# A change to a kernel

A Trainium2 kernel in Tile for eight cores. Each change is traced through the code before it is run; then its result is given, and at the end why.

## The inputs

From the reference program:

~~~python
D_MODEL = 2048
BATCH = 1
SEQ = 256
DEPTH = 1
CHUNK = 64
HEAD_DIM = 128
EPS = 1e-6
A_HEADS = D_MODEL // HEAD_DIM
A_LEFT_CHUNKS = 8
A_BAND = (A_LEFT_CHUNKS + 1) * CHUNK
A_MAX_REL = 128
A_WIDTH = A_HEADS * HEAD_DIM
B_HEADS = D_MODEL // (2 * HEAD_DIM)
B_QK_WIDTH = B_HEADS * 2 * HEAD_DIM
B_V_WIDTH = B_HEADS * 2 * HEAD_DIM
Q_BLOCK = 128
C_WIDTH = D_MODEL
C_GROUPS = 16
CONV_K = 3
N_BRANCH = 3
D_FF = 4 * D_MODEL
IN_COLS = 3 * A_WIDTH + 2 * B_QK_WIDTH + B_V_WIDTH + 3 * C_WIDTH
kernel_name = "chunk_causal_hybrid_gated_trunk"
_drawn_inputs = setup_float32
def setup_float32(seed: int = 0) -> dict:
    key = jax.random.key(0)
    ks = jax.random.split(key, 24)
    f32 = jnp.float32
    def nrm(k, shape, scale):
        return jax.random.normal(k, shape, f32) * scale
    D = D_MODEL
    return {
        "x": nrm(ks[0], (BATCH, SEQ, D), 1.0),
        "norm1_g": 1.0 + nrm(ks[1], (DEPTH, D), 0.02),
        "w_in": nrm(ks[2], (DEPTH, D, IN_COLS), D ** -0.5),
        "w_gate": nrm(ks[3], (DEPTH, D, N_BRANCH * D), D ** -0.5),
        "b_gate": nrm(ks[4], (DEPTH, N_BRANCH * D), 0.01),
        "a_qn_g": 1.0 + nrm(ks[5], (DEPTH, HEAD_DIM), 0.02),
        "a_kn_g": 1.0 + nrm(ks[6], (DEPTH, HEAD_DIM), 0.02),
        "a_rel_bias": nrm(ks[7], (DEPTH, A_HEADS, 2 * A_MAX_REL + 1), 0.1),
        "b_qn_g": 1.0 + nrm(ks[8], (DEPTH, HEAD_DIM), 0.02),
        "b_kn_g": 1.0 + nrm(ks[9], (DEPTH, HEAD_DIM), 0.02),
        "b_lq1": nrm(ks[10], (DEPTH, HEAD_DIM), 0.1),
        "b_lk1": nrm(ks[11], (DEPTH, HEAD_DIM), 0.1),
        "b_lq2": nrm(ks[12], (DEPTH, HEAD_DIM), 0.1),
        "b_lk2": nrm(ks[13], (DEPTH, HEAD_DIM), 0.1),
        "b_subln_g": 1.0 + nrm(ks[14], (DEPTH, 2 * HEAD_DIM), 0.02),
        "c_conv_w": nrm(ks[15], (DEPTH, CONV_K, C_WIDTH), CONV_K ** -0.5),
        "w_o": nrm(ks[16], (DEPTH, D, D), D ** -0.5),
        "norm2_g": 1.0 + nrm(ks[17], (DEPTH, D), 0.02),
        "w_mlp1": nrm(ks[18], (DEPTH, D, D_FF), D ** -0.5),
        "w_mlp2": nrm(ks[19], (DEPTH, D_FF, D), D_FF ** -0.5),
    }
def setup_float32(seed=0):
    import zlib
    import numpy as np
    out = dict(_drawn_inputs(seed))
    spreads = {}
    factors = {'b_gate': 8.0,
     'a_qn_g': 8.0,
     'a_kn_g': 8.0,
     'a_rel_bias': 8.0,
     'b_qn_g': 6.439,
     'b_kn_g': 6.013,
     'b_subln_g': 7.569,
     'norm2_g': 3.45}
    for name, (base, spread) in spreads.items():
        noise = np.random.default_rng([zlib.crc32(name.encode()), seed]).standard_normal(out[name].shape)
        drawn = base * np.exp(spread * noise) if base else spread * noise
        out[name] = __import__('jax').numpy.asarray(drawn.astype(out[name].dtype))
    for name, factor in factors.items():
        out[name] = (out[name] * factor).astype(out[name].dtype)
    return out
def setup_inputs():
    return {k: jnp.asarray(v).astype(jnp.bfloat16) for k, v in setup_float32(0).items()}
~~~

## The kernel

This version passes the check below.

~~~python
import concourse.bass as bass
import concourse.tile as tile
from concourse import mybir
BF = mybir.dt.bfloat16
F16 = mybir.dt.float16
F32 = mybir.dt.float32
AF = mybir.ActivationFunctionType
OP = mybir.AluOpType
PE = mybir.EngineType.PE
X = mybir.AxisListType.X
EPS = 1e-6
GROUP = [list(range(8))]
AX = ("core_a", "core_b", "hbm")
def input_shard_spec():
    return {
        "a_rel_bias": (None, AX, None),
        "c_conv_w": (None, None, AX),
        "w_o": (None, None, AX),
        "norm2_g": (None, AX),
        "w_mlp1": (None, None, AX),
        "w_mlp2": (None, None, AX),
    }
def kernel(tc, ins, outs):
    nc = tc.nc
    V, S, G, T, D = nc.vector, nc.scalar, nc.gpsimd, nc.tensor, nc.sync
    out = outs[0]
    x = ins["x"][0]
    w_in = ins["w_in"][0]
    w_gate = ins["w_gate"][0]
    ext = nc.dram_tensor("rel_ext", [2, 384], BF, kind="Internal")
    from contextlib import ExitStack
    with ExitStack() as es:
        E = es.enter_context
        big = E(tc.tile_pool(name="big", bufs=1))
        sb = E(tc.tile_pool(name="sb", bufs=1))
        wk = E(tc.tile_pool(name="wk", bufs=2))
        ps = E(tc.psum_pool(name="ps", bufs=1))
        KB = 1024
        wA = big.tile([128, 16, 4, 256], BF, name="wA", offset=0)
        wB = big.tile([128, 16, 4, 256], BF, name="wB", offset=32 * KB)
        wG = big.tile([128, 2, 16, 256], BF, name="wG", offset=64 * KB)
        wC = big.tile([128, 2, 16, 256], BF, name="wC", offset=80 * KB)
        og = {(h, c): big.tile([128, 8, n], BF, name=f"og{h}{c}", offset=(96 + o) * KB)
              for h, c, n, o in ((0, 0, 256, 0), (1, 0, 128, 4), (1, 128, 128, 6))}
        hg = [[big.tile([128, 8, 4, 128], BF, name=f"hg{h}{j}", offset=(104 + 16 * h + 8 * j) * KB) for j in range(2)]
              for h in range(2)]
        xs = big.tile([128, 2, 1024], BF, name="xs", offset=136 * KB)
        xown = sb.tile([128, 2, 128], BF, name="xown")
        mixg = [sb.tile([128, 8, 2, 128], BF, name=f"mixg{h}") for h in range(2)]
        x1g = [sb.tile([128, 8, 2, 128], BF, name=f"x1g{h}") for h in range(2)]
        statg = sb.tile([128, 8, 2], F32, name="statg")
        statx = sb.tile([128, 8, 2], F32, name="statx")
        ident = sb.tile([128, 128], BF, name="ident")
        identf = sb.tile([128, 128], F32, name="identf")
        onesb = sb.tile([128, 128], BF, name="onesb")
        mask = sb.tile([128, 128], F32, name="mask")
        epsq = sb.tile([128, 1], F32, name="epsq")
        xv = x.rearrange("(h p) c -> p h c", p=128)
        stage = sb.tile([34, 128], BF, name="stage")
        V.memset(onesb[:], 1.0)
        G.memset(ident[:], 1.0)
        G.affine_select(ident[:], ident[:], [[-1, 128]], OP.is_equal, 0.0, base=0, channel_multiplier=1)
        V.memset(epsq[:], 128.0 * EPS)
        mhalf = sb.tile([128, 1], F32, name="mhalf")
        V.memset(mhalf[:], -0.5)
        S.preload_act_table_set("natural_log_exp_and_others")
        pid = nc.partition_id([mybir.EngineType.SP, mybir.EngineType.Pool])
        c0 = pid * 256
        wiv = w_in.rearrange("(k p) (s c) -> p k s c", p=128, s=9)
        wgv = w_gate.rearrange("(k p) (s c) -> p k s c", p=128, s=3)
        mine = bass.ds(c0, 256)
        def load_vx(k):
            D.dma_start(out=wA[:, k, 0:3], in_=wiv[:, k].rearrange("p (t s) c -> p t s c", s=3)[:, :, 2, mine])
        def load_cg(k, n):
            D.dma_start(out=wA[:, k:k + n, 3], in_=wiv[:, k:k + n, 7, mine])
        S.dma_start(out=xs[:, :, 0:256], in_=xv[:, :, 0:256])
        S.dma_start(out=stage[0:16, :], in_=ins["norm1_g"][0].rearrange("(k p) -> k p", p=128))
        S.dma_start(out=xs[:, :, 256:512], in_=xv[:, :, 256:512])
        load_vx(0)
        G.dma_start(out=xown[:], in_=xv[:, :, bass.ds(pid * 128 + 1024, 128)])
        for k in range(1, 16):
            if k == 3:
                D.dma_start(out=xs[:, :, 512:1024], in_=xv[:, :, 512:1024])
            load_vx(k)
            if k == 7:
                load_cg(0, 4)
                load_cg(4, 4)
        load_cg(8, 8)
        for i, s in ((2, 3), (3, 4), (0, 0), (1, 1)):
            for q in range(2):
                D.dma_start(out=wB[:, 8 * q:8 * q + 8, i], in_=wiv[:, 8 * q:8 * q + 8, s, mine])
        for t, i, src, s in ((wC, 1, wiv, 6), (wC, 0, wgv, 2), (wG, 0, wgv, 0), (wG, 1, wgv, 1)):
            for q in range(2):
                D.dma_start(out=t[:, i, 8 * q:8 * q + 8], in_=src[:, 8 * q:8 * q + 8, s, mine])
        def pace(d, after):
            if after is not None:
                tc.add_manual_dep(d.ins, after.ins.name, mybir.DependencyInfo(
                    mybir.DependencyClass.Sync, mybir.DependencyReason.DATA), reason="pace")
        def small_inputs():
            bgv = ins["b_gate"][0].rearrange("(s c) -> s c", s=3)
            G.dma_start(out=stage[16:18, :], in_=ins["norm2_g"][0].rearrange("(k p) -> k p", p=128))
            G.dma_start(out=stage[18:24, :], in_=ins["c_conv_w"][0].rearrange("j (a p) -> (j a) p", p=128))
            G.dma_start(out=stage[24:26, :], in_=bgv[2, mine].rearrange("(a p) -> a p", p=128))
            for i, nm in enumerate(["a_qn_g", "a_kn_g", "b_qn_g", "b_kn_g", "b_lq1", "b_lk1", "b_lq2", "b_lk2"]):
                G.dma_start(out=stage[26 + i:27 + i, :], in_=ins[nm][:, :])
            rb = ins["a_rel_bias"]
            rrow = sb.tile([2, 384], BF, name="rrow")
            G.dma_start(out=rrow[:, 0:257], in_=rb[0])
            bgab = sb.tile([128, 2, 256], BF, name="bgab")
            G.dma_start(out=bgab[:], in_=bgv[0:2, mine].unsqueeze(0).broadcast_to([128, 2, 256]))
            subg = sb.tile([128, 256], BF, name="subg")
            G.dma_start(out=subg[:], in_=ins["b_subln_g"][0:1, :].broadcast_to([128, 256]))
            G.tensor_copy(rrow[:, 257:384], rrow[:, 256:257].to_broadcast([2, 127]))
            G.dma_start(out=ext[:, :], in_=rrow[:])
            hk = sb.tile([128, 2, 2, 128], BF, name="hk")
            for j in range(2):
                G.dma_start(out=hk[:, j], in_=bass.AP(ext, 1 + 128 * j, [[1, 128], [384, 2], [1, 128]]))
            return bgab, subg, hk
        G.tensor_copy(identf[:], ident[:])
        G.memset(mask[:], 0.0)
        G.memset(mask[0:64, 64:128], -1e30)
        xT = big.tile([128, 16, 256], BF, name="xT", offset=152 * KB)
        xg = big.tile([128, 16, 256], BF, name="xg", offset=144 * KB)
        def acc(nm, shape=None, dt=F32):
            return ps.tile(shape or [128, 512], dt, name=nm, tag="acc", bufs=6)
        def trt(nm, shape, dt=BF):
            return ps.tile(shape, dt, name=nm, tag="tr", bufs=2)
        E(tc.manual_schedule(engines={PE}))
        first = ExitStack()
        cc = first.enter_context(tc.collective(
            replica_groups=GROUP,
            shared_outs=[xT[:, 8:16], statx[:]] + [t[:] for t in mixg + x1g + [statg] + hg[0] + hg[1] + list(og.values())],
            sems=13,
        ))
        warm = ps.tile([128, 512], F32, name="warm", tag="acc", bufs=6)
        for i in range(20):
            T.matmul(warm[:, 0:128], onesb[:], onesb[:], start=True, stop=True)
        cols = sb.tile([128, 34], F32, name="cols")
        def g1_cols():
            tg = acc("tg", [128, 16], BF)
            T.transpose(tg[:], stage[0:16, :], ident[0:16, 0:16])
            V.tensor_copy(cols[:, 0:16], tg[:])
        ssq = sb.tile([128, 2, 2], F32, name="ssq")
        sso = sb.tile([128, 2], F32, name="sso")
        def order(a, b):
            tc.add_manual_dep(a.ins, b.ins.name, mybir.DependencyInfo(
                mybir.DependencyClass.NoSync, mybir.DependencyReason.DATA), reason="order")
        def x_piece(k0, n=4):
            tr = trt("xtr", [128, n, 256])
            for kk in range(n):
                for h in range(2):
                    c = (k0 + kk) * 128
                    T.transpose(tr[:, kk, h * 128:h * 128 + 128], xs[:, h, c:c + 128], ident[:])
            if not k0:
                g1_cols()
            for kk in range(n):
                V.tensor_scalar(xg[:, k0 + kk, :], tr[:, kk, :], cols[:, k0 + kk:k0 + kk + 1], None, OP.mult)
            cps.append(S.activation(xT[:, k0:k0 + n], tr[:], AF.Copy))
        cps, own = [], []
        def x_stat(q):
            for h in range(2):
                junk = wk.tile([128, 512], BF, name="junk", bufs=1)
                sq = S.activation(junk[:], xs[:, h, q * 512:q * 512 + 512], AF.Square, accum_out=ssq[:, h, q:q + 1])
                order(sq, own[-1])
        def x_share():
            tr = trt("xtr", [128, 2, 128])
            for h in range(2):
                T.transpose(tr[:, h], xown[:, h], ident[:])
            for h in range(2):
                junk = wk.tile([128, 128], BF, name="junko", bufs=1)
                own.append(S.activation(junk[:], xown[:, h], AF.Square, accum_out=sso[:, h:h + 1]))
                order(own[-1], cps[1])
            xoT = sb.tile([128, 2, 128], BF, name="xoT")
            V.tensor_copy(xoT[:], tr[:])
            sem = cc.sems[12]
            i1 = cc.remote_dma_broadcast_einops(
                xT[:, 8:16], xoT[:].rearrange("p a f -> p (a f)"), remote_sem=sem, repeat="R p f -> S p R f")
            i2 = cc.remote_dma_broadcast_einops(statx[:], sso[:], remote_sem=sem, repeat="R p a -> S p R a")
            res = small_inputs()
            cc.wait_inc(sem, i1 + i2, acquire=[xT[:, 8:16], statx[:]])
            for k in range(8, 16):
                V.tensor_scalar(xg[:, k, :], xT[:, k, :], cols[:, k:k + 1], None, OP.mult)
            return res
        pv = [acc(f"pv{h}", [128, 2, 256]) for h in range(2)]
        pxc = acc("pxc", [128, 2, 256])
        pcg = acc("pcg", [128, 2, 256])
        def cg_half(j):
            for k in range(8 * j, 8 * j + 8):
                for b in range(2):
                    T.matmul(pcg[:, b], wA[:, k, 3, b * 128:b * 128 + 128], xg[:, k, :],
                             start=k == 0 and b == 0, stop=k == 15 and b == 1)
        x_piece(0, 2)
        x_piece(2, 2)
        for i in range(1):
            T.matmul(warm[:, 0:128], onesb[:], onesb[:], start=True, stop=True)
        for k in range(16):
            st, sp = k == 0, k == 15
            for h in range(2):
                T.matmul(pv[h][:], xg[:, k, h * 128:h * 128 + 128], wA[:, k, 0:2], start=st, stop=sp)
            for b in range(2):
                T.matmul(pxc[:, b], wA[:, k, 2, b * 128:b * 128 + 128], xg[:, k, :],
                         start=st and b == 0, stop=sp and b == 1)
            if k == 7:
                cg_half(0)
            if k == 2:
                x_piece(4)
            if k == 3:
                bgab, subg, hk = x_share()
                x_stat(0)
                x_stat(1)
            if k == 10:
                ms = sb.tile([128, 2], F32, name="ms")
                mso = sb.tile([128, 2], F32, name="mso")
                V.reduce_sum(ms[:], ssq[:], axis=X)
                V.reduce_sum(mso[:], statx[:].rearrange("p r h -> p h r"), axis=X)
                V.tensor_tensor(ms[:], ms[:], mso[:], OP.add)
                r1 = sb.tile([128, 2], F32, name="r1")
                V.tensor_scalar(r1[:], ms[:], 1.0 / 2048, EPS, OP.mult, OP.add)
                S.activation(r1[:], r1[:], AF.Ln)
                S.activation(r1[:], r1[:], AF.Exp, scale=-0.5)
                pR = trt("pR", [128, 2, 128], F32)
                dg = big.tile([128, 2, 128], F32, name="dg", offset=136 * KB)
                dgh = big.tile([128, 2, 128], BF, name="dgh", offset=137 * KB)
                dgl = big.tile([128, 2, 128], BF, name="dgl", offset=137 * KB + 512)
                for h in range(2):
                    V.tensor_scalar(dg[:, h], identf[:], r1[:, h:h + 1], None, OP.mult)
                V.tensor_copy(dgh[:], dg[:])
                V.tensor_tensor(dgl[:], dg[:], dgh[:], OP.subtract)
                T.matmul(pR[:], onesb[:], dgh[:], start=True, stop=False)
                T.matmul(pR[:], onesb[:], dgl[:], start=False, stop=True)
                R1 = sb.tile([128, 256], F32, name="R1")
                S.activation(R1[:], pR[:].rearrange("p a b -> p (a b)"), AF.Copy)
                R2 = sb.tile([128, 256], F32, name="R2")
                G.tensor_tensor(R2[:], R1[:], R1[:], OP.mult)
                xh = big.tile([128, 16, 256], F16, name="xh", offset=136 * KB)
                for k2 in range(16):
                    V.scalar_tensor_tensor(xh[:, k2], xT[:, k2], cols[:, k2:k2 + 1], R1[:], OP.mult, OP.mult)
            if k == 12:
                ts = trt("ts", [128, 34])
                T.transpose(ts[:], stage[:, :], ident[0:34, 0:34])
                V.tensor_copy(cols[:, 16:34], ts[:, 16:34])
            if k == 14:
                gqk = sb.tile([128, 4], F32, name="gqk")
                V.tensor_scalar(gqk[:], cols[:, 26:30], 128.0 ** 0.25, None, OP.mult)
                g2h = sb.tile([128, 2], F32, name="g2h")
                V.tensor_scalar(g2h[:], cols[:, 16:18], 0.5, None, OP.mult)
                nbc = sb.tile([128, 2], F32, name="nbc")
                V.tensor_scalar(nbc[:], cols[:, 24:26], 0.5, None, OP.mult)
        cg_half(1)
        lp = sb.tile([128, 2], F32, name="lp")
        lph = sb.tile([128, 2], BF, name="lph")
        lpl = sb.tile([128, 2], BF, name="lpl")
        for i in range(2):
            V.tensor_tensor(lp[:, i:i + 1], cols[:, 30 + 2 * i:31 + 2 * i], cols[:, 31 + 2 * i:32 + 2 * i], OP.mult)
        V.tensor_copy(lph[:], lp[:])
        V.tensor_tensor(lpl[:], lp[:], lph[:], OP.subtract)
        xo = sb.tile([128, 2, 256], BF, name="xo")
        G.tensor_copy(xo[:], xT[:, bass.ds(pid * 2, 2), :])
        wo = big.tile([128, 16, 256], BF, name="wo", offset=152 * KB)
        wov = ins["w_o"][0].rearrange("(k p) c -> p k c", p=128)
        for k in range(0, 16, 8):
            D.dma_start(out=wo[:, k:k + 8], in_=wov[:, k:k + 8])
        xog = sb.tile([128, 2, 256], BF, name="xog")
        for b in range(2):
            G.tensor_scalar(xog[:, b], xo[:, b], cols[:, 16 + b:17 + b], None, OP.mult)
        subg8 = sb.tile([128, 256], F32, name="subg8")
        G.tensor_scalar(subg8[:], subg[:], 0.8, None, OP.mult)
        vt = [sb.tile([128, 2, 256], BF, name=f"vt{h}") for h in range(2)]
        for h in range(2):
            S.activation(vt[h][:], pv[h][:], AF.Copy, scale=r1[:, h:h + 1])
        def bc2(t):
            return t[:].unsqueeze(1).broadcast_to([128, 2, 256])
        u = big.tile([128, 2, 258], F32, name="u", offset=0)
        G.memset(u[:, :, 0:2], 0.0)
        cgs = big.tile([128, 2, 256], F32, name="cgs", offset=3 * KB)
        V.tensor_tensor(cgs[:], pcg[:], bc2(R2), OP.mult)
        V.tensor_tensor(u[:, :, 2:258], cgs[:], pxc[:], OP.mult)
        yc = big.tile([128, 2, 256], F32, name="yc", offset=5 * KB)
        for b in range(2):
            w = lambda j: cols[:, 18 + 2 * j + b:19 + 2 * j + b]
            V.tensor_scalar(yc[:, b], u[:, b, 2:258], w(2), None, OP.mult)
            V.scalar_tensor_tensor(yc[:, b], u[:, b, 1:257], w(1), yc[:, b], OP.mult, OP.add)
            V.scalar_tensor_tensor(yc[:, b], u[:, b, 0:256], w(0), yc[:, b], OP.mult, OP.add)
        HALF = [slice(0, 128), slice(128, 256)]
        FULL = slice(0, 256)
        qkn = [big.tile([128, 2, 256], F16, name=f"qkn{i}", offset=(144 + i) * KB) for i in range(4)]
        pqk, sqs = {}, {}
        def fB(k, sec, b):
            return wB[:, k, sec, b * 128:b * 128 + 128]
        def fC(k, sec, b):
            return wC[:, sec, k, b * 128:b * 128 + 128]
        def chan(pt, w, sec, b, sl, mid={}):
            for k in range(16):
                if k in mid:
                    mid[k]()
                T.matmul(pt[:, b, sl], w(k, sec, b), xh[:, k, sl], start=k == 0, stop=k == 15)
        def qk_proj(i, mid=None):
            pqk[i] = acc(f"pqk{i}", [128, 2, 256])
            chan(pqk[i], fB, i, 0, FULL)
            if mid:
                mid()
            chan(pqk[i], fB, i, 1, FULL)
            sqs[i] = big.tile([128, 512], BF, name=f"sq{i}", offset=(9 + i) * KB)
            S.activation(sqs[i][:], pqk[i][:].rearrange("p a b -> p (a b)"), AF.Square)
        def qk_norm(i):
            ss = trt(f"ss{i}", [128, 512], F32)
            T.matmul(ss[:], onesb[:], sqs[i][:], start=True, stop=True)
            t = (big.tile([128, 2, 256], F32, name=f"qkt{i}", offset=13 * KB) if i % 2
                 else big.tile([128, 2, 256], F32, name=f"qkt{i}", offset=22 * KB))
            S.activation(t[:], ss[:].rearrange("p (a b) -> p a b", a=2), AF.Ln, bias=epsq[:])
            e = S.activation(t[:], t[:], AF.Exp, scale=-0.5)
            if i == 1:
                order(S.preload_act_table_set("exp_and_others"), e)
            V.scalar_tensor_tensor(qkn[i][:], pqk[i][:], gqk[:, i:i + 1], t[:], OP.mult, OP.mult)
        UN = [(0, 1, 0), (0, 1, 1), (2, 3, 0), (2, 3, 1)]
        def scores(o2, un, h):
            iq, ik, b = UN[un]
            q = qkn[iq][:, b, HALF[h]]
            for kb in range(h + 1):
                o = o2[:, kb * 128:kb * 128 + 128]
                T.matmul(o, q, qkn[ik][:, b, HALF[kb]], start=True, stop=True)
        P, PT, an, acts = {}, {}, {}, {}
        ssum = [sb.tile([128, 4], F32, name=f"ssum{h}") for h in range(2)]
        nm = [sb.tile([128, 4], F32, name=f"nm{h}") for h in range(2)]
        def softmax(g, h):
            n = 128 * (h + 1)
            sc = acc(f"sc{g}{h}", [128, 2, n])
            for i in range(2):
                scores(sc[:, i], 2 * g + i, h)
            if g:
                dg = sc[:, :, n - 128:n]
                V.tensor_tensor(dg, dg, mask[:].unsqueeze(1).broadcast_to([128, 2, 128]), OP.add)
            else:
                V.tensor_tensor(sc[:], sc[:], relb[:, :, 256 - n:256], OP.add)
            V.reduce_max(nm[h][:, 2 * g:2 * g + 2], sc[:], axis=X, negate=True)
            for i in range(2):
                un = 2 * g + i
                if g and h:
                    p = big.tile([128, n], F32, name=f"P{h}{un}", offset=(14 + un) * KB)
                else:
                    p = sb.tile([128, n], F32 if g else BF, name=f"P{h}{un}")
                S.activation(p[:], sc[:, i], AF.Exp, bias=nm[h][:, un:un + 1], accum_out=ssum[h][:, un:un + 1])
                P[h, un] = p
            if g:
                c = sb.tile([128, 1], F32, name=f"cB{h}")
                V.reciprocal(c[:], ssum[h][:, 3:4])
                V.scalar_tensor_tensor(c[:], c[:], ssum[h][:, 2:3], nlam[:], OP.mult, OP.mult)
                pb = sb.tile([128, n], BF, name=f"PB{h}")
                V.scalar_tensor_tensor(pb[:], P[h, 3][:], c[:], P[h, 2][:], OP.mult, OP.add)
                P[h, 2] = pb
        def p_trans(g, h):
            n = h + 1
            us = [2] if g else [0, 1]
            t = trt(f"pT{g}{h}", [128, len(us), n, 128])
            for i, un in enumerate(us):
                for kb in range(n):
                    T.transpose(t[:, i, kb], P[h, un][:, kb * 128:kb * 128 + 128], ident[:])
            s = (big.tile([128, len(us), n, 128], BF, name=f"PT{g}{h}", offset=150 * KB + g * KB) if h
                 else sb.tile([128, len(us), n, 128], BF, name=f"PT{g}{h}"))
            V.tensor_copy(s[:], t[:])
            PT[g, h] = s
        def p_v(g):
            o2 = acc(f"o{g}", [128, 2, 256])
            for h in range(2):
                for kb in range(h + 1):
                    if g:
                        T.matmul(o2[:, h], PT[g, h][:, 0, kb], vt[kb][:, 1, :], start=kb == 0, stop=kb == h)
                if g == 0:
                    for i in range(2):
                        for kb in range(h + 1):
                            T.matmul(o2[:, h, i * 128:i * 128 + 128], PT[g, h][:, i, kb],
                                     vt[kb][:, 0, i * 128:i * 128 + 128], start=kb == 0, stop=kb == h)
            rs = [sb.tile([128, 2], F32, name=f"rs{g}{h}") for h in range(2)]
            q = [sb.tile([128, 1], F32, name=f"bq{g}{h}") for h in range(2)]
            for h in range(2):
                an[g, h] = big.tile([128, 256], F32, name=f"an{g}{h}", offset=(18 + 2 * h + g) * KB)
                if g:
                    V.reciprocal(rs[h][:, 0:1], ssum[h][:, 2:3])
                    junk = wk.tile([128, 256], BF, name="junkb")
                    acts[f"sq{h}"] = S.activation(junk[:], o2[:, h], AF.Square, scale=rs[h][:, 0:1], accum_out=q[h][:])
                else:
                    V.reciprocal(rs[h][:], ssum[h][:, 0:2])
            for h in range(2):
                if g:
                    G.tensor_scalar(q[h][:], q[h][:], 1.0 / 256, EPS, OP.mult, OP.add)
                    G.tensor_tensor(q[h][:], q[h][:], mhalf[:], OP.pow)
                    V.tensor_tensor(q[h][:], q[h][:], rs[h][:, 0:1], OP.mult)
                    V.scalar_tensor_tensor(an[g, h][:], o2[:, h], q[h][:], subg8[:], OP.mult, OP.mult)
                else:
                    V.tensor_tensor(an[g, h][:].rearrange("p (i d) -> p i d", i=2),
                                    o2[:, h].rearrange("p (i d) -> p i d", i=2),
                                    rs[h][:].unsqueeze(2).broadcast_to([128, 2, 128]), OP.mult)
        def gate_ab(h, g, mid={}):
            pg = acc(f"pg{h}{g}", [128, 256])
            for k in range(16):
                if k in mid:
                    mid[k]()
                T.matmul(pg[:], xh[:, k, HALF[h]], wG[:, g, k, :], start=k == 0, stop=k == 15)
            z = wk.tile([128, 256], F32, name="gz", bufs=3)
            V.tensor_tensor(z[:], pg[:], bgab[:, g], OP.add)
            S.activation(z[:], z[:], AF.Tanh, scale=0.5)
            return z
        def gated(h, g, z):
            m = (big.tile([128, 256], F32, name=f"m{h}{g}", offset=28 * KB + g * KB) if h
                 else big.tile([128, 256], BF, name=f"m{h}{g}", offset=148 * KB + g * 512))
            V.scalar_tensor_tensor(m[:], z[:], 1.0, an[g, h][:], OP.add, OP.mult)
            return m
        cmix = big.tile([128, 2, 256], F32, name="cmix", offset=7 * KB)
        def c_half(h, pt_bg, pt_gc):
            sl = HALF[h]
            y2 = wk.tile([128, 2, 128], F32, name="y2", bufs=1)
            V.tensor_tensor(y2[:], pt_bg[:, :, sl], yc[:, :, sl], OP.mult)
            z = wk.tile([128, 2, 128], F32, name="gcz", bufs=1)
            for b in range(2):
                order(S.activation(z[:, b], pt_gc[:, b, sl], AF.Tanh, scale=0.5, bias=nbc[:, b:b + 1]), acts["sq1"])
            V.scalar_tensor_tensor(cmix[:, :, sl], z[:], 1.0, y2[:], OP.add, OP.mult)
        paced = {}
        def mix(h, ms_):
            t = trt(f"mT{h}", [128, 2, 128], F32)
            for a in range(2):
                for i, m in enumerate(ms_):
                    T.matmul(t[:, a], m[:, a * 128:a * 128 + 128], ident[:], start=i == 0, stop=i == len(ms_) - 1)
            mt = sb.tile([128, 2, 128], BF, name=f"mixT{h}")
            paced[f"mix{h}"] = V.tensor_tensor(mt[:], t[:], cmix[:, :, HALF[h]], OP.add)
            inc = cc.remote_dma_broadcast_einops(mixg[h][:], mt[:], remote_sem=cc.sems[10 + h], repeat="R p a f -> S p R a f")
            cc.wait_inc(cc.sems[10 + h], inc, acquire=[mixg[h][:]])
        x1b = [sb.tile([128, 2, 128], BF, name=f"x1b{h}") for h in range(2)]
        stat = sb.tile([128, 2], F32, name="stat")
        st_sq = {}
        def out_proj(h, cc, sem):
            po = acc(f"po{h}", [128, 2, 128])
            for b in range(2):
                for k in range(16):
                    T.matmul(po[:, b], wo[:, k, b * 128:b * 128 + 128], mixg[h][:, k // 2, k % 2], start=k == 0, stop=k == 15)
            xs1 = sb.tile([128, 2, 128], BF, name=f"x1s{h}")
            for b in range(2):
                paced[f"x1{h}"] = V.scalar_tensor_tensor(
                    xs1[:, b], po[:, b], g2h[:, b:b + 1], xog[:, b, HALF[h]], OP.mult, OP.add)
            inc = cc.remote_dma_broadcast_einops(x1g[h][:], xs1[:], remote_sem=sem, repeat="R p a f -> S p R a f")
            cc.wait_inc(sem, inc, acquire=[x1g[h][:]])
            x1f = wk.tile([128, 2, 128], F32, name="x1f", bufs=1)
            V.scalar_tensor_tensor(x1f[:], po[:], 0.5, xo[:, :, HALF[h]], OP.mult, OP.add)
            sq = sb.tile([128, 2, 128], BF, name=f"x1q{h}")
            S.activation(sq[:], x1f[:], AF.Square)
            S.activation(x1b[h][:], x1f[:], AF.Copy)
            st_sq[h] = sq
        qk_proj(2)
        qk_proj(3, lambda: qk_norm(2))
        pl = trt("pl", [128, 2], F32)
        T.matmul(pl[:], onesb[:], lph[:], start=True, stop=False)
        T.matmul(pl[:], onesb[:], lpl[:], start=False, stop=True)
        le = sb.tile([128, 2], F32, name="le")
        S.activation(le[:], pl[:], AF.Exp)
        nlam = sb.tile([128, 1], F32, name="nlam")
        V.tensor_scalar(nlam[:], le[:, 1:2], le[:, 0:1], 0.2, OP.subtract, OP.subtract)
        qk_proj(0, lambda: qk_norm(3))
        relb = big.tile([128, 2, 256], F32, name="relb", offset=26 * KB)
        def flipped(j):
            h = hk[:, j]
            return bass.AP(h.tensor, h.offset + 127, [list(h.ap[0]), list(h.ap[1]), [-1, 128]])
        G.tensor_copy(relb[:, :, 0:128], flipped(1))
        G.tensor_tensor(relb[:, :, 128:256], flipped(0), mask[:].unsqueeze(1).broadcast_to([128, 2, 128]), OP.add)
        def mid1():
            qk_norm(0)
            softmax(1, 0)
            softmax(1, 1)
        qk_proj(1, mid1)
        w1 = big.tile([128, 16, 1024], BF, name="w1", offset=32 * KB)
        w1v = ins["w_mlp1"][0].rearrange("(k p) c -> p k c", p=128)
        def load_w1(i, after=None):
            k, c = 2 * (i % 8), 512 * (i // 8)
            pace(D.dma_start(out=w1[:, k:k + 2, c:c + 512], in_=w1v[:, k:k + 2, c:c + 512]), after)
        for i in range(9):
            load_w1(i)
        pbg = acc("pbg", [128, 2, 256])
        chan(pbg, fC, 1, 0, HALF[0])
        qk_norm(1)
        chan(pbg, fC, 1, 1, HALF[0])
        def trans_b():
            p_trans(1, 0)
            p_trans(1, 1)
        def soft_a():
            softmax(0, 0)
            softmax(0, 1)
        def trans_a():
            p_trans(0, 0)
            p_trans(0, 1)
        pgc = acc("pgc", [128, 2, 256])
        chan(pgc, fC, 0, 0, HALF[0], {6: trans_b})
        chan(pgc, fC, 0, 1, HALF[0], {4: soft_a})
        za = gate_ab(0, 0, {2: lambda: p_v(1)})
        zb = gate_ab(0, 1, {2: trans_a, 10: lambda: p_v(0)})
        c_half(0, pbg, pgc)
        ma = gated(0, 0, za)
        mb = gated(0, 1, zb)
        za1 = gate_ab(1, 0, {15: lambda: mix(0, [ma, mb])})
        ma1 = gated(1, 0, za1)
        mb1 = gated(1, 1, gate_ab(1, 1))
        chan(pbg, fC, 1, 0, HALF[1])
        out_proj(0, cc, cc.sems[9])
        chan(pbg, fC, 1, 1, HALF[1])
        chan(pgc, fC, 0, 0, HALF[1])
        chan(pgc, fC, 0, 1, HALF[1])
        c_half(1, pbg, pgc)
        msum = big.tile([128, 256], BF, name="msum", offset=151 * KB + 512)
        G.tensor_tensor(msum[:], ma1[:], mb1[:], OP.add)
        mix(1, [msum])
        w2 = [big.tile([128, 8, 4, 256], BF, name=f"w2{j}", offset=(64 + 16 * j) * KB) for j in range(2)]
        w2v = ins["w_mlp2"][0].rearrange("(r j f p) c -> p j r f c", p=128, j=2, f=4)
        def load_w2(i, after):
            pace(D.dma_start(out=w2[i // 8][:, i % 8], in_=w2v[:, i // 8, i % 8]), after)
        for i in range(9, 14):
            load_w1(i, paced["mix0"])
        for i in range(14, 16):
            load_w1(i, paced["x10"])
        load_w2(0, paced["x10"])
        for i in range(1, 6):
            load_w2(i, paced["mix1"])
        hid = [big.tile([128, 8, 128], BF, name=f"hid{h}", offset=2 * h * KB) for h in range(2)]
        def mlp1(h, j, after=None):
            ph = acc(f"ph{h}{j}", [128, 4, 128])
            for f in range(4):
                fb = j * 4 + f
                for k in range(16):
                    T.matmul(ph[:, f], w1[:, k, fb * 128:fb * 128 + 128], x1g[h][:, k // 2, k % 2], start=k == 0, stop=k == 15)
                if after:
                    after(f)
            rl = big.tile([128, 4, 128], F32, name=f"rl{h}{j}", offset=(4 + 2 * j) * KB)
            S.activation(rl[:], ph[:], AF.Relu)
            paced[f"hid{h}{j}"] = V.tensor_tensor(hid[h][:, j * 4:j * 4 + 4], rl[:], rl[:], OP.mult)
        def stats():
            pst = trt("pst", [128, 2], F32)
            for h in range(2):
                for b in range(2):
                    T.matmul(pst[:, h:h + 1], st_sq[h][:, b], onesb[:, 0:1], start=b == 0, stop=b == 1)
            V.tensor_copy(stat[:], pst[:])
            inc = cc.remote_dma_broadcast_einops(statg[:], stat[:], remote_sem=cc.sems[8], repeat="R p a -> S p R a")
            cc.wait_inc(cc.sems[8], inc, acquire=[statg[:]])
        x1t = [big.tile([128, 2, 128], F32, name=f"x1t{h}", offset=(22 + h) * KB) for h in range(2)]
        def x1back(h):
            t = trt(f"x1T{h}", [128, 2, 128])
            for b in range(2):
                T.transpose(t[:, b], x1b[h][:, b], ident[:])
            paced[f"back{h}"] = S.activation(x1t[h][:], t[:], AF.Copy)
        def send_hid(h, j):
            inc = cc.remote_dma_broadcast_einops(
                hg[h][j][:], hid[h][:, j * 4:j * 4 + 4], remote_sem=cc.sems[2 * h + j], repeat="R p a f -> S p R a f")
            cc.wait_inc(cc.sems[2 * h + j], inc, acquire=[hg[h][j][:]])
        mlp1(0, 0, lambda f: out_proj(1, cc, cc.sems[7]) if f == 3 else None)
        for i in range(6, 16):
            load_w2(i, paced["x11"])
        send_hid(0, 0)
        mlp1(0, 1, lambda f: stats() if f == 2 else None)
        send_hid(0, 1)
        mlp1(1, 0)
        send_hid(1, 0)
        def back(f):
            if f == 1:
                x1back(0)
                x1back(1)
        mlp1(1, 1, back)
        send_hid(1, 1)
        r2 = sb.tile([128, 2], F32, name="r2")
        V.reduce_sum(r2[:], statg[:].rearrange("p r h -> p h r"), axis=X)
        V.tensor_scalar(r2[:], r2[:], 1.0 / 2048, EPS, OP.mult, OP.add)
        V.reciprocal(r2[:], r2[:])
        for h, c, n in ((0, 0, 256), (1, 0, 128), (1, 128, 128)):
            po2 = acc(f"po2{h}{c}", [128, n])
            i = 0
            for j in range(2):
                for r in range(8):
                    for f in range(4):
                        T.matmul(po2[:], hg[h][j][:, r, f], w2[j][:, r, f, c:c + n], start=i == 0, stop=i == 63)
                        i += 1
            ot = sb.tile([128, n], BF, name=f"ot{h}{c}")
            V.scalar_tensor_tensor(ot[:], po2[:], r2[:, h:h + 1],
                                   x1t[h][:].rearrange("p a b -> p (a b)")[:, c:c + n], OP.mult, OP.add)
            slot = 4 + h + c // 128
            inc = cc.remote_dma_broadcast_einops(og[h, c][:], ot[:], remote_sem=cc.sems[slot], repeat="R p f -> S p R f")
            cc.wait_inc(cc.sems[slot], inc, acquire=[og[h, c][:]])
            D.dma_start(out=out[0, h * 128:h * 128 + 128, :].rearrange("p (r f) -> p r f", r=8)[:, :, c:c + n],
                        in_=og[h, c][:])
        first.close()
~~~

## The check

Each version is built for the chip and then run in the instruction-level simulator with its race detector on. The run must end, and the outputs must be finite and agree with the reference within bounds. A version can fail by a data race, a semaphore race, a deadlock, NaN or inf, wrong values, a read of memory that it has not written, or a refusal by the build. The simulator fills memory that was never written with NaN and refuses most reads of bytes that still belong to an earlier tile. Tile gives a tile its slot at its first write; tiles of one tag take their slots in the order in which the code first writes them, while other ready work may be reordered; a deadlock over slots is found when the kernel is built.

## Change 1, to the kernel above

~~~diff
--- before.py
+++ after.py
@@ -178,9 +178,20 @@
             i2 = cc.remote_dma_broadcast_einops(statx[:], sso[:], remote_sem=sem, repeat="R p a -> S p R a")
             res = small_inputs()
             cc.wait_inc(sem, i1 + i2, acquire=[xT[:, 8:16], statx[:]])
-            for k in range(8, 16):
+            for k in range(8, 10):
                 V.tensor_scalar(xg[:, k, :], xT[:, k, :], cols[:, k:k + 1], None, OP.mult)
-            return res
+            ms = sb.tile([128, 2], F32, name="ms")
+            mso = sb.tile([128, 2], F32, name="mso")
+            V.reduce_sum(ms[:], ssq[:], axis=X)
+            V.reduce_sum(mso[:], statx[:].rearrange("p r h -> p h r"), axis=X)
+            V.tensor_tensor(ms[:], ms[:], mso[:], OP.add)
+            r1 = sb.tile([128, 2], F32, name="r1")
+            V.tensor_scalar(r1[:], ms[:], 1.0 / 2048, EPS, OP.mult, OP.add)
+            S.activation(r1[:], r1[:], AF.Ln)
+            S.activation(r1[:], r1[:], AF.Exp, scale=-0.5)
+            for k in range(10, 16):
+                V.tensor_scalar(xg[:, k, :], xT[:, k, :], cols[:, k:k + 1], None, OP.mult)
+            return res + (r1,)
         pv = [acc(f"pv{h}", [128, 2, 256]) for h in range(2)]
         pxc = acc("pxc", [128, 2, 256])
         pcg = acc("pcg", [128, 2, 256])
@@ -205,19 +216,10 @@
             if k == 2:
                 x_piece(4)
             if k == 3:
-                bgab, subg, hk = x_share()
+                bgab, subg, hk, r1 = x_share()
                 x_stat(0)
                 x_stat(1)
-            if k == 10:
-                ms = sb.tile([128, 2], F32, name="ms")
-                mso = sb.tile([128, 2], F32, name="mso")
-                V.reduce_sum(ms[:], ssq[:], axis=X)
-                V.reduce_sum(mso[:], statx[:].rearrange("p r h -> p h r"), axis=X)
-                V.tensor_tensor(ms[:], ms[:], mso[:], OP.add)
-                r1 = sb.tile([128, 2], F32, name="r1")
-                V.tensor_scalar(r1[:], ms[:], 1.0 / 2048, EPS, OP.mult, OP.add)
-                S.activation(r1[:], r1[:], AF.Ln)
-                S.activation(r1[:], r1[:], AF.Exp, scale=-0.5)
+            if k == 12:
                 pR = trt("pR", [128, 2, 128], F32)
                 dg = big.tile([128, 2, 128], F32, name="dg", offset=136 * KB)
                 dgh = big.tile([128, 2, 128], BF, name="dgh", offset=137 * KB)
@@ -235,7 +237,7 @@
                 xh = big.tile([128, 16, 256], F16, name="xh", offset=136 * KB)
                 for k2 in range(16):
                     V.scalar_tensor_tensor(xh[:, k2], xT[:, k2], cols[:, k2:k2 + 1], R1[:], OP.mult, OP.mult)
-            if k == 12:
+            if k == 13:
                 ts = trt("ts", [128, 34])
                 T.transpose(ts[:], stage[:, :], ident[0:34, 0:34])
                 V.tensor_copy(cols[:, 16:34], ts[:, 16:34])
~~~

### Trace

1. The diff, hunk by hunk.
- Hunk 1, inside `x_share()`: the scaling loop over `range(8, 16)` is split into `range(8, 10)` and `range(10, 16)`. Between the halves stand `ms`, `mso`, `r1` (pool `sb`, each [128, 2] F32), two `V.reduce_sum`, one add, one scale-and-add, `Ln` and `Exp`. The return value gains `r1`.
- Hunk 2, in the k loop at `k == 3`: four names are unpacked instead of three. The block at `k == 10` loses its statistics lines, and its remainder (`pR`, `dg`, `dgh`, `dgl`, `R1`, `R2`, `xh`) moves to `k == 12`.
- Hunk 3: the `ts` transpose and the copy into `cols[:, 16:34]` move from `k == 12` to `k == 13`. Both `pR` and `ts` use PSUM tag "tr" with 2 slots.

2. The split loop. `range(8, 10)` gives k = 8, 9 and `range(10, 16)` gives k = 10 to 15, eight columns in all as before. Each reads `xT[:, k, :]` after `cc.wait_inc(sem, i1 + i2, acquire=[xT[:, 8:16], statx[:]])`, and `cols[:, k:k + 1]` from `g1_cols`, which wrote `cols[:, 0:16]` in `x_piece(0, 2)`. Every `xg` column from 8 to 15 is still written in the text before the matmuls of k = 8 and up. This place closes.

3. The moved read of `statx`. `V.reduce_sum(mso[:], statx[:].rearrange("p r h -> p h r"), axis=X)` follows the same `wait_inc`, whose acquire list includes `statx[:]`. The broadcast of `sso` supplies it: `sso[:, h:h + 1]` is written by the two `own` activations earlier in `x_share`. So `mso` reads data that has arrived, shape [128, 2, 8] reduced to [128, 2].

4. The moved read of `ssq`. The line is `V.reduce_sum(ms[:], ssq[:], axis=X)`. Who writes `ssq`, and is it before this read? The only writer in the printed code is in `x_stat(q)`: `accum_out=ssq[:, h, q:q + 1]`. The tile comes from `ssq = sb.tile([128, 2, 2], F32, name="ssq")`, with no memset after it.

The calls at `k == 3` run by hand:
- `bgab, subg, hk, r1 = x_share()` runs first, and inside it the `reduce_sum` over `ssq` is emitted.
- `x_stat(0)` comes next: h = 0 writes `ssq[:, 0, 0]`, h = 1 writes `ssq[:, 1, 0]`.
- `x_stat(1)` writes `ssq[:, 0, 1]` and `ssq[:, 1, 1]`.

At k = 0, 1 and 2 neither function is called; k = 2 calls only `x_piece(4)`, which does not touch `ssq`. So on reaching the `reduce_sum` none of the four columns has a writer in the text. In the version before, the read stood at `k == 10`, seven trips after both `x_stat` calls.

5. Could scheduling rescue that read? Dependencies follow the written order: a reader is tied to writers that precede it. Here there are none, so the read is not made to wait for the Square activations. The relation runs the other way: each Square writes bytes that an earlier instruction reads, and must therefore stay behind the `reduce_sum`. The explicit edge `order(sq, own[-1])` only holds the Squares behind the `own` activation, and does not bring them ahead of the reduction. `x_stat` also cannot precede `x_share` as written, since it needs `own[-1]`. No order that keeps these edges gives the read valid data.

6. What does the read meet? `ssq` has no write ahead of it, so it reads bytes that the run has not written under that name; the fill there is NaN. Pool `sb` has bufs=1 and each tile here has its own name, so no earlier tile of the same tag could have left valid sums. A tile gets its slot at its first write, and this read comes before that. How the builder treats a reader of a tile without a slot is not in the printed code. If the bytes get through, `ms` is NaN, then `r1` through `Ln` and `Exp`, then `R1`, `xh`, and nearly everything after. The first event is the read itself.

7. Is there a cycle that would come first? The `reduce_sum` into `ms` waits on no Square. The add waits on `mso`, which waits on the remote increments. The Squares wait for the reduction and for `own[-1]`. On ScalarE the `Ln` needs the VectorE result, which needs `statx`; nothing in that chain needs a Square. No circle of waits appears.

8. New operands. `ms`, `mso` and `r1` are SBUF F32; `V.reduce_sum` of `ssq` [128, 2, 2] along X gives [128, 2], matching `ms`. `Ln` and `Exp` run on ScalarE over SBUF. All are legal. `return res + (r1,)` concatenates the tuple from `small_inputs` with one element, giving four, and the call unpacks four. `r1` is bound in the outer function before `dg` and `vt` read it.

9. The block at `k == 12`. `pR` still takes a "tr" slot before `ts`, now at k = 13, so the sequence of first writes in that tag is unchanged: three xtr pieces, the share's xtr, `pR`, `ts`. `dg`, `dgh` and `dgl` at 136 and 137 KB lie over `xs`, whose last readers are the Squares of `x_stat` at k = 3, in the text well before. `xh` covers 136 to 144 KB and reads `xT` at 152 KB up, so its writes do not overlap its inputs.

10. `ts` at `k == 13`. `cols[:, 16:34]` is first read at `k == 14` by `gqk`, `g2h` and `nbc`, so one trip later is still in time. `stage[16:34]` is filled by `small_inputs` at k = 3. It closes.

11. Weighing. Loop split, return value, tags and the moved `pR` and `ts` blocks hold. The read of `ssq` in `x_share` precedes its only writers, on every schedule that keeps the written order. The forecast is a failure by reading memory never written. A NaN appearing downstream is the consequence and ranks second; a refusal by the build over a tile read before it has a slot is a further possibility.

Verdict before the run: it reads memory that it has not written, or goes out of bounds (chance of passing: 3 in 100).

### Result

The version read memory that it had not written, or went out of bounds.

~~~text
concourse.bass_interp.WorkerFailure: Worker process crashed during simulation: 1 (exit code 1), 2 (exit code 1), 3 (exit code 1), 4 (exit code 1), 5 (exit code 1), 6 (exit code 1), 7 (exit code 1), 8 (exit code 1)
Worker 1 raised RuntimeError: Attempt to read data for sbuf tensor ssq_214 (id: 35) accessed memory that's uninitialized
(The other workers' errors are in this exception's `raised`, and on stderr.)
~~~

## Trying a fix

Step 4 found it: the message's `ssq_214` is the tile `ssq`, read by `V.reduce_sum(ms[:], ssq[:], axis=X)` before `x_stat` writes it. A repair must put both `x_stat` calls between `own` and that read, so they move into `x_share` with the statistics.

~~~diff
--- before.py
+++ after.py
@@ -183,4 +183,6 @@
             ms = sb.tile([128, 2], F32, name="ms")
             mso = sb.tile([128, 2], F32, name="mso")
+            x_stat(0)
+            x_stat(1)
             V.reduce_sum(ms[:], ssq[:], axis=X)
             V.reduce_sum(mso[:], statx[:].rearrange("p r h -> p h r"), axis=X)
@@ -218,6 +220,4 @@
             if k == 3:
                 bgab, subg, hk, r1 = x_share()
-                x_stat(0)
-                x_stat(1)
             if k == 12:
                 pR = trt("pR", [128, 2, 128], F32)
~~~

Both halves of `xs` are squared into all four columns of `ssq` before the reduction in the text, and `own[-1]` already exists there. No tile or semaphore count is added. The Squares read only `xs`, so they need no remote data, and `dg` at 136 KB comes later. What remains is a fault hidden behind the first, in the blocks moved to `k == 12` and `k == 13`; their operands and slots appear sound. Chance of passing: 93 in 100.

The patched version passed the check.

The run confirms that with both `x_stat` calls ahead of the reduction the reads are of written bytes and the outputs agree with the reference; the patched version was not run on a chip. The patch cures the fault and gives up no part of the change. The calls could also stand right after the loop that fills `own`. The moves to `k == 12` and `k == 13` passed with the rest, but no run tested them alone.

## Why change 1 failed

Tile ties a reader only to writers that stand before it in the written order; a writer that comes later must stay behind the read. The rule comes from Tile's tracking of accesses in code order, and the run bears it out. In the kernel before the change the reduction at `k == 10` followed both calls at `k == 3`. A chip would be harmed: the code makes `r1` from whatever bytes lie in `ssq`, so the normalisation would be wrong (not run).

The trace in hindsight. The forecast was right, and by the true cause. Steps 4 and 5 decided it and hold: the first lists the writers and runs the calls by hand, the second closes the escape through reordering.

The result settles the doubt in step 6: the simulator stopped at the read, so neither a build refusal nor a downstream NaN came first. The trace named no second fault, and none showed after the repair. The moves to `k == 12` and `k == 13`, closed in steps 9 and 10, stay in the patched version, which passed.

To carry over. When a read is moved earlier, as this reduction was into a helper function, list every writer of its operand, including those through `accum_out=`, and check that the writes whose values it needs come before the new place in the written order.
